# A change to a kernel

A Trainium2 kernel in Tile. Each change is traced through the code before it is run; then its result is given, and at the end why.

## The inputs

From the reference program:

~~~python
D_MODEL = 1024
BATCH = 1
SEQ = 512
DEPTH = 1
ATTN_HEADS = 8
ATTN_HEAD_DIM = 64
ATTN_WIDTH = ATTN_HEADS * ATTN_HEAD_DIM
KV_LATENT = 128
IDX_HEADS = 8
IDX_HEAD_DIM = 64
TOPK_MAX = 256
Q_BLOCK = 128
POOL_WINDOWS = (2, 4, 8, 16)
POOL_GROUP = 128
POOL_WIDTH = len(POOL_WINDOWS) * POOL_GROUP
N_EXPERTS = 32
TOP_K_EXPERTS = 4
D_FF = 1024
SWIGLU_LIMIT = 7.0
SWIGLU_ALPHA = 1.702
MOE_BLOCK = 128
DEEPNORM_ALPHA = (2.0 * DEPTH) ** 0.25
DEEPNORM_BETA = (8.0 * DEPTH) ** -0.25
LN_EPS = 1e-5
N_MOD = 6
IN_SIZES = (ATTN_WIDTH, KV_LATENT, IDX_HEADS * IDX_HEAD_DIM, IDX_HEAD_DIM, IDX_HEADS, POOL_WIDTH, 2 * D_MODEL)
IN_COLS = sum(IN_SIZES)
kernel_name = 'hybrid_dsa_pool_moe_deepnorm_block'
_drawn_inputs = setup_inputs
def setup_inputs(seed: int = 0) -> dict:
    key = jax.random.key(seed)
    ks = jax.random.split(key, 24)
    f32 = jnp.float32
    L, D, E, F, R = DEPTH, D_MODEL, N_EXPERTS, D_FF, KV_LATENT
    nrm = lambda k, shape, s: jax.random.normal(k, shape, f32) * s
    return {
        'x': nrm(ks[0], (BATCH, SEQ, D), 1.0),
        'c': nrm(ks[1], (BATCH, D), 1.0),
        'w_ada': nrm(ks[2], (L, D, N_MOD * D), 0.5 * D ** -0.5),
        'b_ada': nrm(ks[3], (L, N_MOD * D), 0.01),
        'w_in': nrm(ks[4], (L, D, IN_COLS), D ** -0.5),
        'kv_norm_g': 1.0 + nrm(ks[5], (L, R), 0.02),
        'w_uk': nrm(ks[6], (L, R, ATTN_HEADS, ATTN_HEAD_DIM), R ** -0.5),
        'w_uv': nrm(ks[7], (L, R, ATTN_HEADS, ATTN_HEAD_DIM), R ** -0.5),
        'w_pool_group': nrm(ks[8], (L, len(POOL_WINDOWS), POOL_GROUP, POOL_GROUP), POOL_GROUP ** -0.5),
        'pool_scale': 1.0 + nrm(ks[9], (L, POOL_WIDTH), 0.02),
        'w_branch_attn': nrm(ks[10], (L, ATTN_WIDTH, D), ATTN_WIDTH ** -0.5),
        'w_branch_pool': nrm(ks[11], (L, POOL_WIDTH, D), POOL_WIDTH ** -0.5),
        'w_out': nrm(ks[12], (L, D, D), D ** -0.5 * DEEPNORM_BETA),
        'ln1_g': 1.0 + nrm(ks[13], (L, D), 0.02),
        'ln1_b': nrm(ks[14], (L, D), 0.02),
        'w_router': nrm(ks[15], (L, D, E), D ** -0.5),
        'b_router': nrm(ks[16], (L, E), 0.01),
        'w_gate_up': nrm(ks[17], (L, E, D, 2 * F), D ** -0.5),
        'b_gate_up': nrm(ks[18], (L, E, 2 * F), 0.01),
        'w_down': nrm(ks[19], (L, E, F, D), F ** -0.5 * DEEPNORM_BETA),
        'b_down': nrm(ks[20], (L, E, D), 0.01),
        'ln2_g': 1.0 + nrm(ks[21], (L, D), 0.02),
        'ln2_b': nrm(ks[22], (L, D), 0.02),
    }
def setup_inputs(seed=0):
    import zlib
    import numpy as np
    out = dict(_drawn_inputs(seed))
    spreads = {}
    factors = {'b_ada': 5.966,
     'kv_norm_g': 34.57,
     'pool_scale': 119.619,
     'b_router': 22.889,
     'b_gate_up': 55.741,
     'b_down': 39.512,
     'ln2_g': 21.023,
     'ln2_b': 21.408}
    for name, (base, spread) in spreads.items():
        noise = np.random.default_rng([zlib.crc32(name.encode()), seed]).standard_normal(out[name].shape)
        drawn = base * np.exp(spread * noise) if base else spread * noise
        out[name] = __import__('jax').numpy.asarray(drawn.astype(out[name].dtype))
    for name, factor in factors.items():
        out[name] = (out[name] * factor).astype(out[name].dtype)
    return out
~~~

## The kernel

This version passes the check below. Parts that the changes do not touch are left out, as marked.

~~~python
from contextlib import ExitStack
from itertools import chain, cycle
import concourse.bass as bass
import concourse.tile as tile
from concourse import mybir
from concourse.masks import make_identity
from concourse._compat import with_exitstack
import concourse._compat as _compat
def _quiet(msg, *args, **kwargs):
    pass
_compat.warn_once_per_call_stack = _quiet
_compat.log.warn_once_per_call_stack = _quiet
bass.log.warn_once_per_call_stack = _quiet
F32 = mybir.dt.float32
FR = mybir.dt.float32r
BF = mybir.dt.bfloat16
I32 = mybir.dt.int32
AF = mybir.ActivationFunctionType
OP = mybir.AluOpType
AX = mybir.AxisListType
P = 128
S = 512
D = 1024
KD = D // P
NT = S // P
H = 8
HD = 64
R = 128
E = 32
FF = 1024
TOPK = 128
Q0, CK0, QI0, KI0, WI0, U0, G0 = 0, 512, 640, 1152, 1216, 1224, 1736
ALPHA = 2.0 ** 0.25
EPS = 1e-5
NEG = -3.0e38
TAKEN = -3.3e38
BIG = 1.0e30
LIMIT = 7.0
SWI = 1.702
# ... lines 40 to 46 stand in the diff
AT_ONCE = ("bias", "aT", "p_two", "p_all", "x_le", "p_cnt", "p_kc", "p_rank", "x_scr", "p_pick", "sl_v0", "sl_rd0", "sl_un", "sl_wr0", "xg", "p_mat", "perm_i")
LAST = ("wp", "usum", "relu", "dist", "wpg", "ckv", "bada")
KINDS = "NNNNNNNNTNNTNNWWWWWWWWWWWWNNNNNN"
FIRST = 1
TRIPLE, WIDE, NARROW = (tuple(j for j in range(E) if KINDS[j] == kind) for kind in "TWN")
RANKED = tuple(range(FIRST)) + TRIPLE + WIDE + NARROW[FIRST:]
@with_exitstack
def tile_hybrid_block(ctx, tc, x, c, w_ada, b_ada, w_in, kv_norm_g, w_uk, w_uv, w_pool_group,
                      pool_scale, w_branch_attn, w_branch_pool, w_out, ln1_g, ln1_b, w_router,
                      b_router, w_gate_up, b_gate_up, w_down, b_down, ln2_g, ln2_b, out):
    nc = tc.nc
    x2, out2 = x[0], out[0]
    w_ada, w_in = w_ada[0], w_in[0]
    w_gate_up, b_gate_up, w_down, b_down = w_gate_up[0], b_gate_up[0], w_down[0], b_down[0]
    psum = ctx.enter_context(tc.tile_pool(name="psum", bufs=1, space=bass.MemoryType.PSUM))
    consts = ctx.enter_context(tc.tile_pool(name="consts", bufs=1))
    stream = ctx.enter_context(tc.tile_pool(name="stream", bufs=1))
    dram = ctx.enter_context(tc.tile_pool(name="dram", bufs=1, space=bass.MemoryType.DRAM))
    keep = ctx.enter_context(tc.tile_pool(name="keep", bufs=1))
    front, wp_tags = ExitStack(), chain(("wp",) + PARTS + FIRST_PAIRS, cycle(("wp",) + PARTS))
    ft = front.enter_context(tc.tile_pool(name="front", bufs=1))
    ft_last = front.enter_context(tc.tile_pool(name="front_last", bufs=1))
    ctx.enter_context(tc.manual_schedule())
    def bank(tag, shape=None, dt=F32):
        bufs = {"a": 4, "b": 2, "c": 2}[tag]
        return psum.tile(shape or [P, 512], dt, name="ps_" + tag, tag=tag, bufs=bufs)
    def raw_tile(shape):
        return stream.tile(shape, F32, name="raw", tag="raw", bufs=RAW)
    def slot(shape, tag, dt=F32, bufs=1, name=None):
        pool = stream if tag in LASTING else ft_last if tag in LAST else ft
        return pool.tile(shape, dt, name=name or tag, tag=tag, bufs=bufs)
    def kept(shape, name, dt=F32, bufs=1):
        return keep.tile(shape, dt, name=name, tag=name, bufs=bufs)
    class Feed:
        def __init__(self):
            self.queue, self.tiles, self.inflight, self.marks, self.limit = [], {}, 0, set(), RAW
        def add(self, key, load, ring=True, after=None):
            self.queue.append((key, load, ring, after))
        def pump(self):
            while self.queue:
                key, load, ring, after = self.queue[0]
                if (ring and self.inflight >= self.limit) or (after is not None and after not in self.marks):
                    return
                self.queue.pop(0)
                self.tiles[key] = load()
                self.inflight += ring
        def done(self):
            self.inflight -= 1
            self.pump()
        def mark(self, name):
            self.marks.add(name)
            self.pump()
    class Weights:
        def __init__(self, at):
            self.at = at
        def gate_up(self, rows):
            def load(w, k):
                nc.sync.dma_start(w, self.matrix(w_gate_up)[k * P:(k + 1) * P, :])
            return [lambda w, k=k: load(w, k) for k in rows]
        def matrix(self, w):
            e = self.at()
            return w[e] if isinstance(e, int) else w[bass.ds(e, 1)].rearrange("o k n -> (o k) n")
        def down(self):
            def load(w, q):
                nc.sync.dma_start(w.rearrange("p (a n) -> p a n", a=2), self.matrix(w_down)[
                    q * 2 * P:(q + 1) * 2 * P, :].rearrange("(a p) n -> p a n", p=P))
            return [lambda w, q=q: load(w, q) for q in range(KD // 2)]
    moe = {}
    def expert_of(j):
        if j < FIRST:
            return lambda: j
        box = []
        def at():
            if not box:
                box.append(nc.values_load(moe["perm_i"][0:1, j:j + 1], engines=[mybir.EngineType.SP],
                                          min_val=0, max_val=E - 1))
            return box[0]
        return at
    def phases_of():
        order, late = [], None
        for j in range(E):
            if j in TRIPLE + (FIRST, E - 1):
                order += [late, ("G", j)]
            else:
                order += [("G", j)] + ([late] if late else [])
            late = ("D", j)
        return order + [late]
    def sources_of(order):
        w = [Weights(expert_of(j)) for j in range(E)]
        return [(f, KINDS[j]) for kind, j in order
                for f in (w[j].gate_up(range(KD)) if kind == "G" else w[j].down())]
    class Stream:
        def __init__(self, sources, slots, early=()):
            self.sources, self.slots, self.early = list(sources), list(slots), list(early)
            self.queue, self.held, self.parts, self.count, self.spent = [], [], 0, 0, None
            self.split_from = min(i for i, (_, kind) in enumerate(self.sources) if kind != "N")
        def load(self, more):
            for _ in range(more):
                if not self.sources:
                    return
                slot_of = self.slots[0]
                if slot_of in self.early and self.count > self.split_from - AHEAD - 2:
                    self.slots.pop(0)
                    continue
                w = slot_of()
                self.slots.append(self.slots.pop(0))
                src, kind = self.sources.pop(0)
                src(w)
                self.count += 1
                chunk = {"w": w, "whole": kind == "N", "kept": kind == "T", "done": False}
                self.queue.append(chunk)
                self.held.append(chunk)
        def release(self, chunk):
            chunk["done"] = True
            while self.held and self.held[0]["done"]:
                self.held.pop(0)
                self.load(1)
        def unsplit(self):
            return [c for c in self.queue[:AHEAD + 1] if not c["whole"] and "lo" not in c]
        def halve(self, n):
            n = min(n, AHEAD + 1 - sum("hi" in c for c in self.queue))
            for c in [c for c in self.unsplit() if "hi" not in c][:max(n, 0)]:
                c["hi"] = part_tile("w_hi")
                nc.scalar.activation(c["hi"], c["w"], AF.Copy)
        def fetch(self):
            if not self.unsplit() or self.parts > AHEAD:
                return
            c = self.unsplit()[0]
            if "hi" not in c:
                self.halve(1)
            c["lo"] = part_tile("w_lo")
            nc.vector.tensor_sub(c["lo"], c["w"], c["hi"].bitcast(F32))
            self.parts += 1
            if not c["kept"]:
                self.release(c)
        def next(self, ahead=AHEAD):
            if self.spent is not None:
                self.release(self.spent)
                self.spent = None
            while self.parts < ahead + 1 and self.unsplit():
                self.fetch()
            c = self.queue.pop(0)
            if not c["whole"]:
                self.parts -= 1
            if not c["done"]:
                self.spent = c
            return c
    def raw_slot(shape=(P, 2048), dt=F32, name="raw"):
        return raw_tile(list(shape))
# ... lines 196 to 202 stand in the diff
    ring_slots, late_slots, last_slot = [raw_slot] * RAW, [slot_at(tag) for tag in LATE], slot_at("x_1")
    early_slots = [slot_at(tag) for tag in EARLY + PARTS]
    feed, ada_feed = Feed(), Feed()
    ones = consts.tile([P, 1], F32, name="ones")
    nc.vector.memset(ones, 1.0)
    warm = slot([P, 1], "warm")
    nc.scalar.activation(warm, ones, AF.Sigmoid)
    cp = slot([12, P], "cp")
    nc.scalar.dma_start(cp[0:8], c.rearrange("b (k p) -> (b k) p", p=P))
    nc.scalar.dma_start(cp[8:12], pool_scale.rearrange("b (k p) -> (b k) p", p=P))
    bada = slot([12, 512], "bada")
    nc.scalar.dma_start(bada, b_ada.rearrange("b (n q) -> (b n) q", q=512))
    def loader(shape, *parts, tile_of=raw_tile, eng=nc.sync):
        def load():
            w = tile_of(shape)
            for view, src in parts:
                eng.dma_start(view(w), src)
            return w
        return load
    whole = lambda w: w
    w_in_v = w_in.rearrange("(k p) n -> p k n", p=P)
    wba = w_branch_attn[0].rearrange("(k p) n -> p k n", p=P)
    wbp = w_branch_pool[0].rearrange("(k p) n -> p k n", p=P)
    wo = w_out[0].rearrange("(k p) n -> p k n", p=P)
    def ada_src(n, k):
        return w_ada[k * P:(k + 1) * P, n * 2048:(n + 1) * 2048]
    w_ada_v = w_ada[:, 0:2048].rearrange("(k p) (i o n) -> p k i o n", p=P, i=2, o=4)
    def add_ada1(o):
        for q in range(2):
            feed.add(("ada1", o, q), loader([P, 4, 2, 256], *[
                (lambda w, i=i: w[:, :, i], w_ada_v[:, 4 * q:4 * q + 4, i, o, :]) for i in range(2)]))
    x_two = [kept([P, 2, D], f"x_{o}") for o in range(2)]
    x_t = [x_two[t // 2][:, t % 2] for t in range(NT)]
    def load_x(o):
        cs = slice(o * 256, (o + 1) * 256)
        for i in range(2):
            nc.sync.dma_start(x_two[i][:, :, cs], x2[2 * i * P:(2 * i + 2) * P, cs].rearrange("(t p) n -> p t n", p=P))
    ADA_SLOTS, ADA_AFTER = ("X", "Y", "X", "Y", "X", "X", "X", "X"), (-1, -1, 0, 1, 2, 4, 5, 6)
    def add_ada(g):
        for j in range(2):
            ada_feed.add(("ada2", g, j), loader([P, 2048], (whole, ada_src(1 + g // 4, 2 * (g % 4) + j)), tile_of=lambda sh, tag={
                "X": ("C3", "D1"), "Y": ("B2", "B3")}[ADA_SLOTS[g]][j]: slot(sh, tag, name="ada2"), eng=nc.gpsimd),
                     ring=False, after=("ada2", ADA_AFTER[g]))
    for g in range(8):
        add_ada(g)
    def add_cols(key, col, width=256):
        feed.add(key, loader([P, KD, width], (whole, w_in_v[:, :, col:col + width])))
    add_cols("ki", KI0, HD + H)
    for o, cols in enumerate(((("qi", 0), QI0), (("qi", 1), QI0 + 256), ("ckv", CK0, R), None)):
        feed.add(("x", o), lambda o=o: load_x(o), ring=False)
        add_ada1(o)
        if cols:
            add_cols(*cols)
    small = {}
    def small_loads(*rows):
        def load():
            for name, shape, tag, src in rows:
                small[name] = slot(shape, tag, name=name)
                nc.sync.dma_start(small[name], src)
        return load
    feed.add("small", small_loads(("kvg", [P, R], "kvg", kv_norm_g.to_broadcast([P, R])),
                                  ("wuk", [P, 512], "u", w_uk[0].rearrange("r h d -> r (h d)")),
                                  ("wpg", [P, 4, P], "wpg", w_pool_group[0].rearrange("g c d -> c g d"))),
             ring=False)
    add_cols(("q", 0), Q0)
    add_cols(("q", 1), Q0 + 256)
    add_cols(("u", 0), U0)
    add_cols(("u", 1), U0 + 256)
    for g in range(4):
        add_cols(("g", 4 + g), G0 + (4 + g) * 256)
        if g % 2 == 0:
            feed.add(("bp", g // 2), loader([P, 4, 512], (whole, wbp[:, :, g * 256:g * 256 + 512])))
# ... lines 275 to 286 left out
    dist = slot([P, S], "dist")
    nc.gpsimd.iota(dist, pattern=[[1, S]], base=-(S - P), channel_multiplier=-1,
# ... lines 289 to 297 left out
    nc.vector.tensor_scalar(negm, dist[:, S - P:], 0.0, NEG, op0=OP.is_gt, op1=OP.mult)
    before = slot([P, P], "before", BF)
    nc.vector.tensor_scalar(before, dist[:, S - P:], 0.0, None, op0=OP.is_gt)
# ... lines 301 to 309 left out
    slots = consts.tile([P, P], BF, name="slots")
    nc.vector.tensor_scalar(slots, dist[:, S - P:], row, 1.0, op0=OP.add, op1=OP.add)
# ... lines 312 to 326 left out
    nc.vector.tensor_scalar(spare, row, float(S), None, op0=OP.add)
    exps = consts.tile([P, E], F32, name="exps")
    nc.gpsimd.iota(exps, pattern=[[1, E]], base=0, channel_multiplier=0, allow_small_or_imprecise_dtypes=True)
    pick_e = consts.tile([P, E], FR, name="pick_e")
# ... lines 331 to 340 left out
    nc.vector.tensor_scalar(fixed, row32, float(FIRST), float(S * E * 2), op0=OP.is_lt, op1=OP.mult)
    pick8 = consts.tile([40, 8], F32, name="pick8")
    nc.vector.tensor_reduce(pick8, ident[0:40, 0:40].rearrange("p (i b) -> p b i", b=8), axis=AX.X, op=OP.add)
    acc_rows = dram.tile([S + P, D], F32, name="acc_rows")
    mod_parts = dram.tile([4, 8, 512], F32, name="mod_parts")
    h2_rows = dram.tile([S, D], F32, name="h2_rows")
    ps = bank("c")
# ... lines 348 to 361 left out
    acc = slot([P, 4, 2, 256], "C0", name="acc")
    mod1 = slot([P, 4, 2, 2], "mod1")
    xT = slot([P, 4, S], "B1", name="xT")
    hv = slot([P, 4, S], "B0", name="hv")
    h_hi = [slot([P, 4, S], f"A{i}", FR, name="h_hi") for i in range(2)]
    h_lo = [slot([P, 4, S], f"A{i + 2}", FR, name="h_lo") for i in range(2)]
# ... lines 368 to 384 left out
        ps = bank("c", [P, 2, 2])
# ... lines 386 to 392 left out
        ps = bank("c")
# ... lines 394 to 401 left out
    def split(raw, view, width, eng=nc.vector):
        pair = slot([P, 2, KD, width], next(wp_tags), FR, name="wp")
# ... lines 404 to 409 left out
    def add_units(key, n=2):
        for j in range(n):
            units.append((key, split, lambda w, j=j: w[:, :, j * P:(j + 1) * P], P, j == n - 1))
    def add_wide(key, j):
        units.append((key, split, lambda w: w[:, :, j * 256:(j + 1) * 256], 256, j == 1))
    for g in range(2):
        add_units(("qi", g))
    units.append(("ckv", split, whole, R, True))
# ... lines 418 to 428 left out
    pairs = []
    def one_pair():
        key, f, view, width, last = units.pop(0)
        raw = feed.tiles[key]
        if width == 256:
            v = view(raw)
            pair = slot([P, 2, 4, 256], next(wp_tags), FR, name="wp")
# ... lines 436 to 441 left out
        pairs.append(pair)
    def fill_pairs():
        while len(pairs) < 3 and units:
            one_pair()
    def next_pair():
        fill_pairs()
        return pairs.pop(0)
    def proj_part(ps, w, ks):
        last = KD - 1
        for part, h in ((0, hh), (1, hh), (0, hl)):
            for k in ks:
                nc.tensor.matmul(ps, w[:, part, k, :], h(k), start=(k == part == 0 and h is hh), stop=(k == last and h is hl))
    def proj():
        w = next_pair()
        ps = bank("a")
# ... lines 457 to 461 left out
    begun = [0] * 6
    def prepare(o):
# ... lines 464 to 469 left out
        while len(pairs) < min(3 + 2 * o, 6):
            one_pair()
    prepare(0)
    for o, at in enumerate((3, 4, 5, 6)):
        for i, w in enumerate(list(pairs)):
            if i == at:
                prepare(o + 1)
            proj_part(outs[i], w, range(begun[i], 2 * o + 2))
            begun[i] = 2 * o + 2
        if o == 0:
            prepare(1)
    pairs.clear()
# ... lines 482 to 484 left out
        ps, w = bank("c"), [ada_feed.tiles["ada2", g, j] for j in range(2)]
# ... lines 486 to 496 left out
    nc.vector.tensor_scalar(dsel[0], dist[:, S - P:], 0.0, -BIG, op0=OP.is_gt, op1=OP.mult)
    nc.vector.tensor_add(dsel[0], dsel[0], dist[:, S - P:])
    relu = slot([P, 2, S], "relu")
    def score_pair(b, j):
        n, dm = (b + 1) * P, dsel[b]
        ps = [bank("b") for _ in range(2)]
# ... lines 503 to 518 left out
    def top_round(b, r):
# ... lines 520 to 523 left out
        if r == TOPK // 8 - 1:
            nc.vector.tensor_scalar(dm, dm, TAKEN, BIG, op0=OP.is_equal, op1=OP.mult)
            nc.vector.scalar_tensor_tensor(dm, dm, -BIG, dist[:, S - n:], op0=OP.add, op1=OP.add)
        return 2 * (n / 960 + 0.07)
    def drain(budget):
        cost = 0.0
        if pair_q:
            b, j = pair_q.pop(0)
# ... lines 532 to 534 left out
        while top_q and cost < budget:
            cost += top_round(*top_q.pop(0))
    BUDGET, STEP_BUDGET = 3.6, 3.0
    kiT = slot([P, S], "kiT")
    wiT = slot([HD + H, S], "pooled", name="wiT")
    qiT = slot([P, 4, S], "C1", name="qiT")
# ... lines 541 to 547 left out
    nc.gpsimd.dma_start(acc_rows[S:, :], zero)
    wi = slot([P, NT, H], "wi")
    ckv = slot([P, NT, R], "ckv")
    ckvT = slot([P, S], "ckvT")
    ssum = slot([P, NT], "ssum")
    sq = hv[:, 0, 0:R]
    nc.scalar.copy(ckvT, firsts[5])
    ps = bank("b", [P, NT, H])
    for t in range(NT):
        nc.tensor.transpose(ps[:, t, :], wiT[HD:, t * P:(t + 1) * P], ident[HD:HD + H, HD:HD + H])
    nc.vector.tensor_copy(wi, ps)
    pair_q.extend((b, j) for b in (3, 2, 1) for j in range(4))
    def normal_ckv():
        ps = bank("c", [P, NT, R])
        for t in range(NT):
            nc.tensor.transpose(ps[:, t, :], ckvT[:, t * P:(t + 1) * P], ident)
        for t in range(NT):
            nc.scalar.activation(sq, ps[:, t, :], AF.Square, accum_out=ssum[:, t:t + 1])
        nc.vector.tensor_scalar(ssum, ssum, 1.0 / R, EPS, op0=OP.mult, op1=OP.add)
        nc.scalar.activation(ssum, ssum, AF.Sqrt)
        nc.vector.reciprocal(ssum, ssum)
        for t in range(NT):
            nc.vector.scalar_tensor_tensor(ckv[:, t, :], ps[:, t, :], ssum[:, t:t + 1], small["kvg"],
                                           op0=OP.mult, op1=OP.mult)
    qT = slot([P, 4, S], "C0", name="qT")
    wukT = slot([P, 4, P], "bada", name="wukT")
    for j in range(4):
        nc.scalar.copy(qT[:, j, :], proj())
        if j == 0:
            normal_ckv()
        if j == 1:
            ps = bank("c")
            for t in range(NT):
                nc.tensor.transpose(ps[:, t * P:(t + 1) * P], ckv[:, t, :], ident)
            nc.scalar.copy(ckvT, ps)
        if j == 2:
            ps = bank("c")
            for i in range(4):
                nc.tensor.transpose(ps[:, i * P:(i + 1) * P], small["wuk"][:, i * P:(i + 1) * P], ident)
            nc.scalar.mul(wukT, ps.rearrange("p (j r) -> p j r", j=4), HD ** -0.5)
        if j % 2:
            ada_group()
        drain(BUDGET)
    yp = [slot([P, 4, S], tag, FR, name="yp") for tag in ("B0", "B1")]
    up, us = slot([P, PAD + S], "u"), slot([P, 2, PAD + S], "usum")
    nc.gpsimd.memset(up[:, 0:PAD], 0.0)
    nc.gpsimd.memset(us[:, :, 0:PAD], 0.0)
    def pool_window(g, ps):
        win = 2 << g
        nc.scalar.copy(up[:, PAD:], ps)
        cur, step, i = up, 1, 0
        while step < win:
            nxt = us[:, i % 2]
            nc.vector.tensor_add(nxt[:, PAD:], cur[:, PAD:], cur[:, PAD - step:PAD + S - step])
            cur, step, i = nxt, step * 2, i + 1
        pooled = slot([P, S], "pooled")
        cnt = slot([P, 16], "cnt")
        nc.vector.scalar_tensor_tensor(pooled, cur[:, PAD:], 1.0 / win, up[:, PAD:], op0=OP.mult, op1=OP.subtract)
        nc.vector.tensor_scalar(cnt, inv_n, float(win), None, op0=OP.min)
        nc.vector.reciprocal(cnt, cnt)
        nc.vector.tensor_mul(cnt, cnt, cur[:, PAD:PAD + 16])
        nc.vector.tensor_sub(pooled[:, 0:16], cnt, up[:, PAD:PAD + 16])
        return g, pooled
    def pool_linear(g, pooled):
        o = bank("c")
        nc.tensor.matmul(o, small["wpg"][:, g, :], pooled, start=True, stop=True)
        sc = cpT[:, 8 + g:9 + g]
        nc.scalar.activation(yp[0][:, g, :], o, AF.Copy, scale=sc)
        nc.vector.scalar_tensor_tensor(yp[1][:, g, :], o, sc, yp[0][:, g, :].bitcast(F32),
                                       op0=OP.mult, op1=OP.subtract)
    late = None
    for g in range(4):
        ps = proj()
        if late:
            pool_linear(*late)
        late = pool_window(g, ps)
        if g % 2 == 0:
# ... lines 625 to 637 stand in the diff
            n = 2 * g + i
            nc.scalar.activation(yb[n // 4][:, n % 4, :], proj(), AF.Sigmoid)
            if late:
                pool_linear(*late)
                late = None
            if i == 0:
                ada_group()
                if g == 3:
                    late_loads()
            drain(2.6)
        w = next_pair()
        for i in range(2):
            n = 2 * g + i
            v = yb[n // 4][:, n % 4, :]
            nc.vector.tensor_mul(v, branch(w, i, yp), v)
            drain(0.6)
    def selected(b):
        while any(v[0] == b for v in pair_q + top_q):
            drain(0.1)
    ga = [slot([P, 4, S], tag, name="ga") for tag in ("C3", "D1")]
    def ga_tile(n):
        nc.scalar.copy(ga[n // 4][:, n % 4, :], proj())
    ya_raw = slot([P, 4, S], "C1", name="ya_raw")
    units_at = [(b, g) for b in (3, 0, 2, 1) for g in range(2)]
    ql = [slot([P, 4, P], tag, name="ql") for tag in ("kiT", "pooled")]
    pT = slot([P, 2, 512], "usum", name="pT")
    oT = slot([P, 2, 512], "relu", name="oT")
    state = {}
    def queries(b):
        qs = slice(b * P, (b + 1) * P)
        for i in range(2):
            hp = slice(i * HD, (i + 1) * HD)
            ps = bank("b", [P, 4, P])
            for j in range(4):
                nc.tensor.matmul(ps[:, j, :], wukT[hp, j, :], qT[hp, j, qs], start=True, stop=True)
            (nc.scalar.copy if i else nc.vector.tensor_copy)(ql[i], ps)
    def logits(u):
        b, g = units_at[u]
        n = (b + 1) * P
        lg = slot([P, 4, S], f"B{u % 2}", name="lg")
        mx = slot([P, 4], "mx", bufs=2)
        sm = slot([P, 4], "sm", bufs=2)
        for i in range(4):
            h = 4 * g + i
            ps = bank("a")
            nc.tensor.matmul(ps[:, 0:n], ql[h % 2][:, h // 2, :], ckvT[:, 0:n], start=True, stop=True)
            nc.vector.scalar_tensor_tensor(lg[:, i, 0:n], dsel[b], 2.0 ** -(h + 1), ps[:, 0:n],
                                           op0=OP.mult, op1=OP.add)
        state[u] = lg, mx, sm
    def exponentials(u):
        lg, mx, sm = state[u]
        n = (units_at[u][0] + 1) * P
        nc.vector.tensor_reduce(mx, lg[:, :, 0:n], axis=AX.X, op=OP.max, negate=True)
        for i in range(4):
            nc.scalar.activation(lg[:, i, 0:n], lg[:, i, 0:n], AF.Exp, bias=mx[:, i:i + 1],
                                 accum_out=sm[:, i:i + 1])
    def weights(u):
        b, g = units_at[u]
        n = (b + 1) * P
        lg, _, sm = state[u]
        nc.vector.reciprocal(sm, sm)
        for i in range(4):
            nc.vector.tensor_scalar(lg[:, i, 0:n], lg[:, i, 0:n], sm[:, i:i + 1], None, op0=OP.mult)
    def outputs(u):
        b, g = units_at[u]
        lg = state[u][0]
        o_ps = bank("b")
        def turn(s):
            ps = bank("c")
            for i in range(4):
                nc.tensor.transpose(ps[:, i * P:(i + 1) * P], lg[:, i, s * P:(s + 1) * P], ident)
            (nc.vector.tensor_copy if s % 2 else nc.scalar.copy)(pT[:, s % 2], ps)
        turn(0)
        for s in range(b + 1):
            if s < b:
                turn(s + 1)
            nc.tensor.matmul(o_ps, ckv[:, s, :], pT[:, s % 2], start=(s == 0), stop=(s == b))
        nc.scalar.copy(oT[:, u % 2], o_ps)
    def values(u):
        b, g = units_at[u]
        ps = bank("b", [P, 2, P])
        for i in range(4):
            h = 4 * g + i
            nc.tensor.matmul(ps[(h % 2) * HD:(h % 2 + 1) * HD, i // 2, :], small["wuv"][:, h * HD:(h + 1) * HD],
                             oT[:, u % 2, i * P:(i + 1) * P], start=True, stop=True)
        nc.scalar.copy(ya_raw[:, 2 * g:2 * g + 2, b * P:(b + 1) * P], ps)
    def later_rows(v):
        nc.sync.dma_start(v[0:32], mod_parts.rearrange("i b q -> (i b) q"))
        nc.sync.dma_start(v[32:40], b_ada[:, 2 * D:].rearrange("b (n q) -> (b n) q", q=512))
        return v
    def mod_row(rows, r):
        ps = bank("c")
        nc.tensor.matmul(ps, pick8[:, r:r + 1].to_broadcast([40, P]), rows, start=True, stop=True)
        return ps
    queries(3)
    selected(3)
    logits(0)
    exponentials(0)
    ga_tile(0)
    for u in range(1, 8):
        if units_at[u][1] == 0:
            queries(units_at[u][0])
            selected(units_at[u][0])
        weights(u - 1)
        logits(u)
        outputs(u - 1)
        exponentials(u)
        drain(STEP_BUDGET)
# ... lines 746 to 761 stand in the diff
    g1 = [slot([P, 512], tag, name="gate1") for tag in ("u", "ckvT")]
    nc.gpsimd.dma_start(a2, ln1_g.to_broadcast([P, D]))
    nc.gpsimd.dma_start(b2, ln1_b.to_broadcast([P, D]))
    ln1_cols = slot([P, 2, KD], "inv_n", name="ln1_cols")
    for i, v in enumerate((ln1_g, ln1_b)):
        nc.gpsimd.dma_start(ln1_cols[:, i], v.rearrange("o (k p) -> p (o k)", p=P))
    a1 = [slot([P, 512], tag, name="a1") for tag in ("dist", "wpg")]
    b1 = [slot([P, 512], tag, name="b1") for tag in ("ckv", "bada")]
    for o in range(2):
        for v, src in ((a1[o], ln1_g), (b1[o], ln1_b)):
            nc.sync.dma_start(v, src[:, o * 512:(o + 1) * 512].to_broadcast([P, 512]))
    def residual(t, *engines):
        for o, eng in zip(range(2), engines or (nc.gpsimd, nc.gpsimd)):
            v = x_t[t][:, o * 512:(o + 1) * 512]
            eng.tensor_mul(v, v, a1[o])
            eng.tensor_add(v, v, b1[o])
    def keep_rows(t):
        nc.gpsimd.dma_start(acc_rows[t * P:(t + 1) * P, :], x_t[t])
    def fill_rows(r):
        cs = slice((r % 2) * 512, (r % 2 + 1) * 512)
        ps = mod_row(prows, r)
        if r < 2:
            nc.scalar.copy(g1[r], ps)
        elif r < 4:
            nc.vector.tensor_add(b2[:, cs], b2[:, cs], ps)
        else:
# ... lines 788 to 794 stand in the diff
        nc.vector.tensor_sub(lo, raw, hi.bitcast(F32))
        feed.done()
        return hi, lo
    mix = [slot([P, 4, S], f"A{i}", FR, name="mix") for i in range(4)]
    def mixed(n, part):
        return mix[2 * part + n // 4][:, n % 4, :]
    def mix_parts(n, m):
        nc.scalar.activation(mixed(n, 0), m, AF.Copy)
# ... lines 803 to 811 stand in the diff
        if prev:
            mix_parts(*prev)
        prev = n, m
        if n == 1:
            wop.append(wo_pair(0))
        if n == 5:
            wop.append(wo_pair(1))
        if n >= 2:
            fill_rows((0, 1, 4, 5, 2, 3)[n - 2])
    mix_parts(*prev)
    for g in (2, 3):
        wop.append(wo_pair(g))
    for v in a1 + b1:
        nc.gpsimd.tensor_scalar(v, v, ALPHA, None, op0=OP.mult)
    phases = phases_of()
    ws = Stream(sources_of(phases), ring_slots + early_slots[4:] + early_slots[:4] + late_slots, early_slots)
    ws.load(RAW + 2)
    def scales(st):
        return scale_of(*spread_of(st))
    def spread_of(st):
        mv = kept([P, 2], "ln_mv", bufs=2)
        rs = kept([P, 2], "ln_rs", bufs=2)
        nc.vector.bn_aggr(mv, st)
        nc.scalar.activation(rs[:, 0:1], mv[:, 1:2], AF.Sqrt, bias=eps)
        return mv, rs
    def scale_of(mv, rs):
        nc.vector.reciprocal(rs[:, 0:1], rs[:, 0:1])
        nc.vector.scalar_tensor_tensor(rs[:, 1:2], mv[:, 0:1], -1.0, rs[:, 0:1], op0=OP.mult, op1=OP.mult)
        return rs
    mask = kept([P, NT, E], "mask")
    gate = kept([P, NT, E], "gate")
    top = slot([P, NT, 8], "top")
    pick = slot([P, NT, 8], "pick")
    nc.gpsimd.memset(pick, -NEG)
    mask_b = kept([P, NT, E], "mask_b", BF)
    w_rt = [slot([P, KD, E], f"dsel{i + 1}", name="w_rt") for i in range(2)]
    rt_rows = slot([P, 2, E], "dsel0", name="rt_rows")
    moved = slot([P, 2, D], "wp", name="moved")
    v_T, h2 = moved[:, 0].rearrange("p (k t) -> p k t", t=P), moved[:, 1]
    def router_weights():
        ps = bank("b", [P, 4, 8])
        for k in range(4):
            nc.tensor.matmul(ps[:, k], prows[:, k * P:(k + 1) * P], pick8, start=True, stop=True)
        cols = slot([P, 2, KD], "cnt", name="rt_cols")
        shift, scale = (ps[:, :, r:r + 2].rearrange("p k h -> p h k") for r in (2, 4))
        for i in range(2):
            c = cols[:, i].rearrange("p (h k) -> p h k", h=2)
            nc.vector.scalar_tensor_tensor(c, scale, 1.0, ln1_cols[:, i].rearrange("p (h k) -> p h k", h=2),
                                           op0=OP.add, op1=OP.mult)
            if i:
                nc.vector.tensor_add(c, c, shift)
            nc.vector.tensor_tensor(w_rt[i], small["wrt"], cols[:, i].rearrange("p (k o) -> p k o", o=1).to_broadcast(
                [P, KD, E]), op=OP.mult)
        ps = bank("b", [P, 2, KD * E])
        for i in range(2):
            nc.tensor.matmul(ps[:, i], ones.to_broadcast([P, P]), w_rt[i].rearrange("p k e -> p (k e)"),
                             start=True, stop=True)
            nc.vector.tensor_reduce(rt_rows[:, i], ps[:, i].rearrange("p (k e) -> p e k", e=E), axis=AX.X, op=OP.add)
        nc.vector.tensor_add(rt_rows[:, 1], rt_rows[:, 1], small["brt"])
    def turn_v(t, h):
        ps = bank("c", [P, 4, P])
        for k in range(4):
            nc.tensor.transpose(ps[:, k], x_t[t][:, (4 * h + k) * P:(4 * h + k + 1) * P], ident)
        nc.scalar.copy(v_T[:, 4 * h:4 * h + 4], ps)
    def route(t):
        ps = bank("b", [P, E])
        for k in range(KD):
            nc.tensor.matmul(ps, v_T[:, k], w_rt[0][:, k, :], start=(k == 0), stop=(k == KD - 1))
        return ps
    def choose(t, ps, rs):
        rl = gate[:, t, :]
        nc.vector.scalar_tensor_tensor(mask[:, t, :], rt_rows[:, 0], rs[:, 1:2], rt_rows[:, 1], op0=OP.mult, op1=OP.add)
        nc.vector.scalar_tensor_tensor(rl, ps, rs[:, 0:1], mask[:, t, :], op0=OP.mult, op1=OP.add)
# ... lines 885 to 899 left out
        ps, (hi, lo), ts = bank("a", [P, 256]), wop[g], slice(t * P, (t + 1) * P)
# ... lines 901 to 979 left out
        at = [i for i in range(len(flags) + 1) if (i > 0 and flags[i - 1]) != (i < len(flags) and flags[i])]
# ... lines 981 to 992 left out
    def batch(keys, col_of, aux_of, kind="", narrow=()):
# ... lines 994 to 1007 left out
        return [lambda i=i: ohs.append(slots_of(col_of(i), narrow=narrow[i])) for i in range(n)] + [finish]
# ... lines 1009 to 1025 left out
    def half_T(src, pair, i):
        ps = []
        def turn():
            ps.append(bank("c", [P, 4, P]))
            for k in range(4):
                nc.tensor.transpose(ps[0][:, k, :], src[:, k * P:(k + 1) * P], ident)
        def parts():
            ks = slice(4 * i, 4 * i + 4)
            if len(pair.shape) == 3:
                nc.scalar.copy(pair[:, ks], ps[0])
                return
            nc.scalar.activation(pair[:, 0, ks, :], ps[0], AF.Copy)
            nc.vector.tensor_sub(pair[:, 1, ks, :], ps[0], pair[:, 0, ks, :].bitcast(F32))
        return [turn, parts]
    def act_pair(other=False, narrow=False):
        shape, dt = ([P, 4, P], F32) if narrow else ([P, 2, KD, P], FR)
# ... lines 1042 to 1044 left out
    def turned(xg, narrow=False, second=False):
# ... lines 1046 to 1048 left out
        pair = mt([P, 2, KD, P], "xT", FR, bufs=2)
# ... lines 1050 to 1069 left out
    def pick_halves(j):
        halves_pick[j] = mt([P, P], "pick_n", FR, bufs=3)
# ... lines 1072 to 1077 left out
    def bias_gu(ps, narrow=False):
# ... lines 1079 to 1081 left out
    def bias_dn(ps, narrow=False):
# ... lines 1083 to 1086 left out
    def products_up(pss, xTs, ws, sel, sel_halves, hooks, bias_last=False):
        wide = [len(ps) == 4 for ps in pss]
        def biases():
            for ps, w in zip(pss, wide):
# ... lines 1091 to 1093 left out
        for k in range(KD):
            chunk = ws.next()
            for ps, xT, w in zip(pss, xTs, wide):
# ... lines 1097 to 1101 left out
    def swiglu(ps, eng=nc.gpsimd):
        act = []
        for i in range(len(ps) // 2):
# ... lines 1105 to 1111 left out
            act.append(l)
# ... lines 1113 to 1116 left out
    def products_down(pss, aTs, ws, sel, sel_halves, hooks):
        wide = [len(ps) == 2 for ps in pss]
        for ps, w in zip(pss, wide):
            add_bias(bias_dn(ps, not w), sel if w else sel_halves, True)
        for q in range(KD // 2):
            chunk = ws.next()
            for ps, aT, w in zip(pss, aTs, wide):
# ... lines 1124 to 1126 left out
        for ps, gt, wr in zip(pss, gts, wrs):
# ... lines 1128 to 1144 left out
    bias, bias_in = mt([P, FF + 512], "bias", FR), mt([P, FF + 512], "aT", name="bias_in")
# ... lines 1146 to 1156 left out
        ps = bank("c", [P, E + 1])
# ... lines 1158 to 1164 left out
    def rank(ps):
        key, cnt, kc, rk = mt([P, E], "x_le"), mt([P, E], "p_cnt"), mt([P, 1], "p_kc"), mt([P, 1], "p_rank")
        nc.vector.scalar_tensor_tensor(key, ps[:, 0:E], float(E), exps, op0=OP.mult, op1=OP.subtract)
        nc.vector.tensor_scalar(key[:, 0:FIRST], exps[:, 0:FIRST], -1.0, float(S * E * 2), op0=OP.mult, op1=OP.add)
# ... lines 1169 to 1173 left out
        moe["pick"] = mt([P, E], "p_pick", FR)
# ... lines 1175 to 1181 left out
        ps = bank("c", [P, E])
# ... lines 1183 to 1186 left out
    def turn_lists():
        turn = []
        for i, v in enumerate((pos1, gate)):
            ps = bank("c", [P, P])
            nc.tensor.transpose(ps, v.rearrange("p t e -> p (t e)"), ident)
            turn.append(mt([P, P], "sw_s", bufs=2, name="p_T"))
# ... lines 1193 to 1195 left out
        ps = bank("c", [P, 2, P])
# ... lines 1197 to 1225 left out
    def extra(kind, jt):
# ... lines 1227 to 1232 left out
        def lists_of():
# ... lines 1234 to 1255 left out
            sl = mt([P, 1], kind + "sl", FR)
# ... lines 1257 to 1261 left out
    ps = bank("c", [P, 1, 3])
# ... lines 1263 to 1288 left out
        ps = bank("c", [P, 1, 3])
# ... lines 1290 to 1293 left out
    prows, gate2 = later_rows(mt([40, 512], "y", bufs=2, name="prows")), mt([P, D], "gate2")
    def second_gate():
        for i in range(2):
            nc.scalar.copy(gate2[:, i * 512:(i + 1) * 512], mod_row(prows, 6 + i))
    hooks = {ph: {} for ph in phases + [("S", j) for j in range(FIRST)]}
    def hook(ph, k, f):
        hooks[ph].setdefault(k, []).append(f)
# ... lines 1301 to 1303 left out
    def gather():
        while more_units and len(gathered) < 2 and more_units[0] in lists:
            u = more_units.pop(0)
            gathered[u] = tokens(lists[u][0], is_narrow(units[u]))
    def turn_steps(unit):
        fs, narrow = [], is_narrow(unit)
        def begin():
            xTs[unit], steps = turned(gathered.pop(units.index(unit)), narrow, unit[1] > 0)
            fs.extend(steps)
            fs.pop(0)()
        return [begin] + [lambda: fs.pop(0)() for _ in range(1 if narrow else 3)]
    def act_steps(unit):
        fs, narrow = [], is_narrow(unit)
        def begin():
            aTs[unit] = act_pair(unit[1] > 0 or unit[0] + 1 in TRIPLE + (FIRST, E - 1), narrow)
            for i in range(1 if narrow else 2):
                fs.extend(half_T(acts[unit][i], aTs[unit], i))
            fs.pop(0)()
        return [begin] + [lambda: fs.pop(0)() for _ in range(1 if narrow else 3)]
    def spread(ph, ks, steps):
        for i, f in enumerate(steps):
            hook(ph, ks[i * len(ks) // len(steps)], f)
    for i, (kind, j) in enumerate(phases):
        if kind == "G":
            if j:
                hook(("G", j), 0, gather)
            if j + 1 < E:
                spread(*((("S", j), (0,)) if j < FIRST else (("G", j), (4, 5, 5, 6))),
# ... lines 1332 to 1345 left out
        at = max(j - 3, 0)
# ... lines 1347 to 1361 left out
        ps = bank("c", [P, NT, P], BF)
# ... lines 1363 to 1366 left out
    for ph in phases:
        kind, j = ph
        last, us = j == E - 1, units_of(j)
        if kind == "G":
            pss = [[bank("b" if b else "a") for _ in range(2 if is_narrow((j, b)) else 4)] for _, b in us]
            products_up(pss, [xTs.pop(u) for u in us], ws, picked(j), halves_pick.get(j), hooks[ph], j == 0)
# ... lines 1373 to 1376 left out
            run(hooks.get(("S", j), {}), 0)
            continue
        _, wr, gt = zip(*[lists[units.index(u)] for u in us])
# ... lines 1380 to 1391 left out
        pss = [[bank("a" if b else "b") for _ in range(1 if is_narrow((j, b)) else 2)] for _, b in us]
        products_down(pss, [aTs.pop(u) for u in us], ws, picked(j), halves_pick.get(j), hooks[ph])
# ... lines 1394 to 1424 left out
    def second_norm():
        ps = [[bank(tag) for _ in range(2)] for tag in ("a", "c", "a", "b")]
# ... lines 1427 to 1436 left out
        spread.append(statistics(ps[2]))
        normal(1, ps[1], spread[1])
        finished(0, (g, g), (v, v))
        spread.append(statistics(ps[3]))
# ... lines 1441 to 1451 left out
    with tc.For_i(0, n_more, 1):
# ... lines 1453 to 1461 left out
        _, wr, gt = lists["l"]
        ps = [bank("a") for _ in range(4)]
# ... lines 1464 to 1468 left out
        ps = [bank("b") for _ in range(2)]
# ... lines 1470 to 1478 left out
def kernel(**inputs):
# ... lines 1480 to 1484 left out
    for name in _INS:
        a = np.ascontiguousarray(inputs[name])
        arrays[f"in_{name}_dram"] = a
        args.append(nc.dram_tensor(f"in_{name}_dram", a.shape, mybir.dt.from_np(a.dtype),
                                   kind="ExternalInput").ap())
    for i, (shape, dtype) in enumerate(_OUTS):
        args.append(nc.dram_tensor(f"out_{i}_dram", shape, mybir.dt.from_np(np.dtype(dtype)),
# ... lines 1492 to 1496 left out
~~~

## The check

Each version is built for the chip and then run in the instruction-level simulator with its race detector on. The run must end, and the outputs must be finite and agree with the reference within bounds. A version can fail by a data race, a semaphore race, a deadlock, NaN or inf, wrong values, a read of memory that it has not written, or a refusal by the build. The simulator fills memory that was never written with NaN and refuses most reads of bytes that still belong to an earlier tile. Tile gives a tile its slot at its first write; tiles of one tag take their slots in the order in which the code first writes them, while other ready work may be reordered; a deadlock over slots is found when the kernel is built.

## Change 1, to the kernel above

~~~diff
--- before.py
+++ after.py
@@ -40,7 +40,7 @@
 PAD = 16
 NB = 4
 RAW, AHEAD = 4, 2
-EARLY, LATE = ("C0", "C1", "C3", "B2"), ("A0", "A1", "A2", "A3")
+EARLY, LATE = ("B1", "C1", "C3", "B2"), ("A0", "A1", "A2", "A3")
 PARTS = ("w_hi", "w_lo")
 FIRST_PAIRS = ("C3", "D1", "B2")
 LASTING = EARLY + LATE + PARTS
@@ -196,7 +196,7 @@
     def slot_at(tag):
         return lambda shape=(P, 2048), dt=F32, name="raw2": (keep if tag == "x_1" else stream if tag in LASTING else mp).tile(
             list(shape), dt, name=name, tag=tag, bufs=1)
-    part_tags, part_turn = {"w_hi": ("C0", "C1", "w_hi"), "w_lo": ("C3", "B2", "w_lo")}, {"w_hi": 0, "w_lo": 0}
+    part_tags, part_turn = {"w_hi": ("B1", "C1", "w_hi"), "w_lo": ("C3", "B2", "w_lo")}, {"w_hi": 0, "w_lo": 0}
     def part_tile(kind):
         part_turn[kind] += 1
         return slot_at(part_tags[kind][part_turn[kind] % 3])(dt=FR, name=kind)
@@ -625,13 +625,15 @@
             ada_group()
         drain(1.5)
     yb = [slot([P, 4, S], f"B{2 + i}", name="yb") for i in range(2)]
-    def branch(w, i, v):
-        ps = bank("a")
+    def branch_part(ps, w, i, v, ks):
         cs = slice(i * P, (i + 1) * P)
-        for k in range(4):
+        for k in ks:
             nc.tensor.matmul(ps, w[:, 0, k, cs], v[0][:, k, :], start=(k == 0), stop=False)
             nc.tensor.matmul(ps, w[:, 0, k, cs], v[1][:, k, :], start=False, stop=False)
             nc.tensor.matmul(ps, w[:, 1, k, cs], v[0][:, k, :], start=False, stop=(k == 3))
+    def branch(w, i, v):
+        ps = bank("a")
+        branch_part(ps, w, i, v, range(4))
         return ps
     for g in range(4):
         for i in range(2):
@@ -746,16 +748,25 @@
         if u < 7:
             ga_tile(u)
         values(u - 1)
-    prows = later_rows(slot([40, 512], "dsel3", name="prows"))
-    weights(7)
-    outputs(7)
-    values(7)
-    ga_tile(7)
-    ya = [slot([P, 4, S], f"B{i}", FR, name="ya") for i in range(2)]
-    for o in range(2):
+    ya = [slot([P, 4, S], tag, FR, name="ya") for tag in ("B0", "C0")]
+    def ya_parts(o):
         v = ya_raw[:, 2 * o:2 * o + 2, :]
         nc.scalar.activation(ya[0][:, 2 * o:2 * o + 2, :], v, AF.Copy)
         nc.vector.tensor_sub(ya[1][:, 2 * o:2 * o + 2, :], v, ya[0][:, 2 * o:2 * o + 2, :].bitcast(F32))
+    prows = later_rows(slot([40, 512], "dsel3", name="prows"))
+    weights(7)
+    ya_parts(0)
+    ga_tile(7)
+    outputs(7)
+    begun, wide = [], [next_pair() for _ in range(2)]
+    def begin(w):
+        for i in range(2):
+            begun.append(bank("a"))
+            branch_part(begun[-1], w, i, ya, range(2))
+    begin(wide[0])
+    values(7)
+    ya_parts(1)
+    begin(wide[1])
     for o in range(2):
         nc.scalar.activation(ga[o], ga[o], AF.Sigmoid)
     a2, b2 = (slot([P, D], tag, name=name) for tag, name in (("usum", "a2"), ("relu", "b2")))
@@ -788,7 +799,7 @@
             nc.vector.scalar_tensor_tensor(a2[:, cs], ps, 1.0, a2[:, cs], op0=OP.add, op1=OP.mult)
             nc.vector.scalar_tensor_tensor(b2[:, cs], ps, 1.0, b2[:, cs], op0=OP.add, op1=OP.mult)
     def wo_pair(g):
-        tags = (("C0", "C1"), ("C3", "B2"), ("D1", "B3"), ("B0", "B1"))[g]
+        tags = (("B1", "C1"), ("C3", "B2"), ("D1", "B3"), ("B0", "C0"))[g]
         hi, lo = (slot([P, KD, 256], tag, FR, name="wo") for tag in tags)
         raw = feed.tiles["wo", g]
         nc.scalar.activation(hi, raw, AF.Copy)
@@ -803,9 +814,13 @@
         nc.vector.tensor_sub(mixed(n, 1), m, mixed(n, 0).bitcast(F32))
     wop, prev = [], None
     for n in range(KD):
-        if n % 2 == 0:
-            w = next_pair()
-        ps = branch(w, n % 2, ya)
+        if n < 4:
+            ps = begun[n]
+            branch_part(ps, wide[n // 2], n % 2, ya, range(2, 4))
+        else:
+            if n % 2 == 0:
+                w = next_pair()
+            ps = branch(w, n % 2, ya)
         m = slot([P, S], ("pooled", "kiT")[n % 2], name="m")
         nc.vector.tensor_mul(m, ps, ga[n // 4][:, n % 4, :])
         nc.gpsimd.tensor_add(m, m, yb[n // 4][:, n % 4, :])
~~~

### Trace

1. The hunks, in order.
- Hunk 1: `EARLY` swaps "C0" for "B1". "B1" joins `LASTING` (pool `stream`), and "C0" leaves it and goes to `ft`.
- Hunk 2: the `w_hi` part tags swap "C0" for "B1".
- Hunk 3: `branch` is split into `branch_part(ps, w, i, v, ks)` and a wrapper; PSUM tag "a".
- Hunk 4: `ya` moves to tags ("B0", "C0"). `ya_parts(0)` and `ga_tile(7)` now come before `outputs(7)`. Two "wp" pairs are taken at once, and four "a" banks are opened in `begun`.
- Hunk 5: the `wo_pair` tags become ("B1","C1") for g=0 and ("B0","C0") for g=3.
- Hunk 6: for n<4 the mix loop finishes the `begun` groups with k=2,3.

2. Hunks 1 and 2, pools and space. `slot` picks `stream if tag in LASTING`, so every "B1" tile (`xT`, `yp[1]`, `lg`, `wo`) moves together, and so does every "C0" tile (`acc`, `qT`, `ya[1]`, `wo`). Each is 2048 four-byte elements, 8192 bytes per partition: [P,4,S], [P,4,2,256], [P,KD,256]. `stream` and `ft` each lose one 8 KiB tag and gain one, so the totals stand. `slot_at("B1")` finds "B1" in `LASTING` and never reaches `mp`.

3. Hunk 3. With `ks=range(4)` the wrapper emits the same twelve matmuls, with `start=(k == 0)` and `stop=(k == 3)`. The `yp` calls are unchanged.

4. Slots for `ya`. Is "B0" free at `ya_parts(0)`? `lg` takes `f"B{u % 2}"`, so unit 6 holds "B0" and unit 7 holds "B1". The last readers of unit 6's `lg` are the transposes in `outputs(6)`, traced in trip u=7 before `ya_parts(0)`. "C0" was last held by `qT`, whose last reader is `queries(1)` at u=6. Both releases depend only on earlier code. The move off "B1" helps because `outputs(7)` still reads "B1" after `ya_parts(0)`, and the new tags avoid a wait for that read.

5. Is `ya_raw` written before `ya_parts(0)` reads `ya_raw[:, 0:2, :]`? `units_at` = (3,0),(3,1),(0,0),(0,1),(2,0),(2,1),(1,0),(1,1). `values(u)` writes `ya_raw[:, 2*g:2*g+2, b*P:(b+1)*P]`.
- Rows 0:2 come from g=0: u=0 writes columns 384:512, u=2 writes 0:128, u=4 writes 256:384, u=6 writes 128:256.
- `values(6)` is `values(u - 1)` in trip u=7, so all 512 columns exist.
- Rows 2:4 come from u=1,3,5,7, and `ya_parts(1)` follows `values(7)`.

Both reads are covered.

6. What `begin` reads. It reads `v[0][:, k, :]` and `v[1][:, k, :]` for k=0,1, which `ya_parts(0)` wrote. The reads at k=2,3 come in the mix loop, after `ya_parts(1)`. `ya_parts(1)` writes rows 2:4, disjoint from the reads of `begin(wide[0])`; these accesses are outside any critical section, where Tile tracks the dependencies. The operands stay FR SBUF tiles into an F32 bank, as before.

7. PSUM tag "a", `bufs` 4. `begun` takes exactly four tiles, which is every slot. Does any other "a" tile get allocated while they are held?
- `ga_tile(7)` calls `proj()` with `bank("a")`. It is now traced before `begin`, and its `nc.scalar.copy` frees the bank with no later dependency.
- `outputs(7)` uses "b" and "c", and `values(7)` uses "b".
- In trips n=0..3, `fill_rows` goes through `mod_row` on "c", and `wo_pair` and `mix_parts` use no PSUM.
- The next "a" tile is at n=4. It waits for `tensor_mul(m, ps, ...)` of n=0, which needs the k=2,3 matmuls of n=0, earlier on TensorE.

No cycle arises on "a".

8. Accumulation across the gap. The Trainium skill, "PSUM — Partial Sum Buffer", states that a `first_mm` matmul clears the written bits of its own bank only. Each `begun` tile is [P,512] F32, 2 KiB, one whole bank. The `start=True` matmuls of `values(7)` and `mod_row` land in "b" and "c" banks. Each group gets `start` at k=0 in `begin` and `stop` at k=3 in the loop. The mapping agrees: `begun` = (wide0,0),(wide0,1),(wide1,0),(wide1,1), and the loop uses `wide[n // 2], n % 2`. The order of summation is unchanged.

9. Order of `units`. Before, the order was `ga_tile(7)`'s pair and then four branch pairs at n=0,2,4,6. Now it is `ga_tile(7)`, `wide[0]`, `wide[1]`, n=4, n=6. The sequence of `next_pair()` calls is the same, so each consumer gets its own pair.

10. Slots of the pairs. This is the main suspicion. `wp_tags` cycles over ("wp","w_hi","w_lo"), three tags with one slot each, and `fill_pairs` fills to 3 before the pop. Call the gate pair G7 and the branch pairs W0..W3. Run by hand:
- `ga_tile(7)`: `pairs` is filled to [G7,W0,W1], G7 is popped, and `proj` issues G7's matmuls.
- First `next_pair()`: `len(pairs)` is 2, so `one_pair` makes W2 in G7's tag. G7's readers are already traced, so this is sound. W0 is popped.
- Second `next_pair()`: `pairs` is [W1,W2], so `one_pair` makes W3. It is three places after W0 in the cycle, so it takes W0's tag.

W0 has not been read yet. Its readers are `begin(wide[0])` and `branch_part(ps, wide[n // 2], ...)` at n=0,1, all traced later.

11. Does W3 exist in `units`, and is it written there? n=6 calls `next_pair()`, so it exists. The writing lines of `one_pair` (436 to 441) are left out. The printed `split(raw, view, width, eng=nc.vector)` and `wo_pair` show a pair filled at once by engine instructions, a ScalarE copy and a VectorE subtract in `wo_pair`, and `pair` is only appended afterwards. In the passing code, W3 is made at n=2, after both `branch` calls on W0.

12. Following the wait. W3's first write needs the slot, which is released only after W0's last reader, the k=2,3 matmuls at n=1. Those matmuls read `ya[0][:, 2:4]` and `ya[1][:, 2:4]`. These come from `ya_parts(1)`, a ScalarE `activation` and a VectorE `tensor_sub`, fed by the `nc.scalar.copy` in `values(7)`. All of them are traced after W3's fill. The kernel runs under `tc.manual_schedule()`, and its hand ordering of `drain`, `late` and `prev` points to program order per engine; what that call does is not among the printed lines. The Trainium skill, "PSUM — Partial Sum Buffer", gives the ScalarE, VectorE and GpSimd queues as strict FIFO. With W3's write ahead of `ya_parts(1)` on either engine, the cycle is: W3 write → W0 release → matmul at n=1 → `ya_parts(1)` → behind the W3 write. Only a reordering of ready work past the stalled write would break it.

13. Hunk 5. For `wo_pair(0)` at n=1, "B1" is free after `outputs(7)`, and "C1" (`ya_raw`) is free after `ya_parts(1)`. `wo_pair(3)` takes "B0" and "C0", the `ya` slots, after the loop's last `branch`. `ws.load(RAW + 2)` takes four ring slots plus `early_slots[4:]`, which is "w_hi" and "w_lo", unchanged. The early "B1" slot follows `wo` g=0 as "C0" did before, so this hunk is consistent.

14. Weighing. The data coverage, the PSUM groups, the tags and the space all close. The open fault is step 10: holding two pairs while `fill_pairs` keeps three ahead asks for four live pairs out of three tags. W3's fill waits on readers that depend on later ScalarE and VectorE work. A pass needs the scheduler to move that work ahead, which the manual schedule argues against. The forecast is a deadlock over the pair slot, found when the kernel is built.

Verdict before the run: it deadlocks (chance of passing: 20 in 100).

### Result

The version deadlocked.

~~~text
DeadlockException: Deadlock detected!
Tile raw_2389 (needed by I-2390, InstDMACopy from kernel.py::219) is waiting for a slot of tag 'raw' (without tag= or offset=, a tile's tag is its name) of pool 'stream' (bufs=4); all of that tag's slots are held by raw_1780, raw_1982, raw_2148, raw_2339.
Tile wp_2386 (needed by I-2387, InstActivation from kernel.py::436) is waiting for a slot of tag 'w_hi' of pool 'stream' (bufs=1); all of that tag's slots are held by wp_2242.
If the tiles on a line above must be live at the same time, raise bufs= for their tag or give some of them another tag.
  line 1508, in kernel: with tile.TileContext(nc) as tc:
~~~

## Trying a fix

Step 10 found this fault: wp_2386 is W3, asking for `w_hi`, and wp_2242 is W0, still unfinished. The wait on raw_2389 is likely its consequence, since W3's fill comes before that load. The second pair must be popped without `fill_pairs`.

~~~diff
--- before.py
+++ after.py
@@ -759,5 +759,5 @@
     ga_tile(7)
     outputs(7)
-    begun, wide = [], [next_pair() for _ in range(2)]
+    begun, wide = [], [next_pair(), pairs.pop(0)]
     def begin(w):
         for i in range(2):
~~~

After the first `next_pair()`, `pairs` holds W1 and W2, so the plain pop leaves three live pairs in three tags. W3 is then filled at n=4, after W0's last readers at n=1. The total of pairs is unchanged. Its raw tile stays held two trips longer than in the passing kernel, but `wo_pair(0)` frees its own at n=1 and `wo_pair(1)` comes at n=5. Left-out placement of the exchanged tags remains the main risk. Chance of passing: 77 in 100.

The patched version passed the check.

The run confirms that popping the second pair without a refill removes the deadlock; the patched version was not run on a chip. It cures the fault for the check and keeps the early `begun` groups. It gives up some look-ahead: W3 is filled at n=4. A lower limit in `fill_pairs` while two pairs are held is another place, untested. That the message's pairs are W3 and W0 rests on left-out lines of `one_pair`.

## Why change 1 failed

The rule that decides the case is that a tile's first write waits for the last use of the tile that holds its slot. That use must not depend on work queued behind the write. `wp_tags` by then cycles over three tags of one slot each, so a pair held unread while three more are made blocks the third of them. In the passing kernel each branch pair was popped at an even n and read by two `branch` calls before the next pop, so a refill took a slot whose readers were already traced.

On a chip. The build stops while the instructions are being ordered, so no program exists and nothing reaches a chip.

The trace in hindsight. Step 10 decided it, and it holds: the second `next_pair()` makes W3 in W0's tag, four live pairs on three slots. Step 11 rested on left-out lines of `one_pair`; the message shows an InstActivation as the waiting write. Step 12 left open what `tc.manual_schedule()` does; the deadlock fits its reading that `ya_parts(1)` was not moved past the stalled write. The trace did not foresee the 'raw' wait, likely secondary, and it named no second fault. The tags, `ya` reads and "a" banks of steps 2 to 9 and 13 stand unchanged in the patched version, which supports those closures under the check.

To carry over. When a change holds several items from a prefetching helper at once, count the held items plus the look-ahead against the slots of the tag cycle. Then check that each refill is traced after the last reader of the tile whose slot it takes, or else that this reader depends on nothing queued behind the refill.
